# A change to a kernel

A Trainium2 kernel in raw Bass. Each change is traced through the code before it is run; then its result is given, and at the end why.

## The inputs

From the reference program:

~~~python
D_MODEL = 1024
BATCH = 1
SEQ = 512
DEPTH = 2
DEC_BATCH = 8
DEC_SEQ = 1
PAST_LEN = 4096
PAGE_SIZE = 128
N_MIXERS = 2
N_RET_LAYERS = (DEPTH + N_MIXERS - 1) // N_MIXERS
N_GDN_LAYERS = DEPTH // N_MIXERS
RET_HEADS = 4
RET_DK = D_MODEL // RET_HEADS
RET_DV = 2 * RET_DK
RET_IN = 2 * RET_HEADS * RET_DK + 2 * RET_HEADS * RET_DV
RET_CHUNK = 64
ROPE_BASE = 10000.0
GDN_HEADS = 8
GDN_DK = 128
GDN_DV = 128
GDN_QKV = GDN_HEADS * (2 * GDN_DK + GDN_DV)
GDN_IN = GDN_QKV + GDN_HEADS * GDN_DV + 2 * GDN_HEADS
CONV_W = 4
GDN_CHUNK = 64
D_FF = 2816
EPS = 1e-6
kernel_name = 'retention_gdn_macaron_decode_step'
_drawn_inputs = setup_inputs
def setup_inputs(seed: int = 0) -> dict:
    key = jax.random.key(seed)
    ks = jax.random.split(key, 17)
    f32 = jnp.float32
    def nrm(k, shape, scale):
        return jax.random.normal(k, shape, f32) * scale
    x_prompt = nrm(ks[0], (BATCH, SEQ, D_MODEL), 1.0)
    x_sample = nrm(ks[1], (DEC_BATCH, DEC_SEQ, D_MODEL), 1.0)
    state_ret = nrm(ks[2], (N_RET_LAYERS, DEC_BATCH, RET_HEADS, RET_DK, RET_DV), 1.0)
    state_gdn = nrm(ks[3], (N_GDN_LAYERS, DEC_BATCH, GDN_HEADS, GDN_DK, GDN_DV), 0.5)
    state_gdn_conv = nrm(ks[4], (N_GDN_LAYERS, DEC_BATCH, CONV_W - 1, GDN_QKV), 1.0)
    norm_g = 1.0 + nrm(ks[5], (DEPTH, 3, D_MODEL), 0.05)
    ffn_gu = nrm(ks[6], (DEPTH, 2, D_MODEL, 2 * D_FF), D_MODEL ** -0.5)
    ffn_down = nrm(ks[7], (DEPTH, 2, D_FF, D_MODEL), D_FF ** -0.5)
    ret_w_in = nrm(ks[8], (N_RET_LAYERS, D_MODEL, RET_IN), D_MODEL ** -0.5)
    ret_w_out = nrm(ks[9], (N_RET_LAYERS, RET_HEADS * RET_DV, D_MODEL), (RET_HEADS * RET_DV) ** -0.5)
    gdn_w_in = nrm(ks[10], (N_GDN_LAYERS, D_MODEL, GDN_IN), D_MODEL ** -0.5)
    gdn_conv_w = nrm(ks[11], (N_GDN_LAYERS, CONV_W, GDN_QKV), CONV_W ** -0.5)
    gdn_a_log = jnp.log(jax.random.uniform(ks[12], (N_GDN_LAYERS, GDN_HEADS), f32, 1.0, 16.0))
    dt = jnp.exp(jax.random.uniform(ks[13], (N_GDN_LAYERS, GDN_HEADS), f32, math.log(1e-3), math.log(1e-1)))
    gdn_dt_bias = dt + jnp.log(-jnp.expm1(-dt))
    gdn_norm_w = 1.0 + nrm(ks[14], (N_GDN_LAYERS, GDN_DV), 0.05)
    gdn_w_out = nrm(ks[15], (N_GDN_LAYERS, GDN_HEADS * GDN_DV, D_MODEL), (GDN_HEADS * GDN_DV) ** -0.5)
    final_g = 1.0 + nrm(ks[16], (D_MODEL,), 0.05)
    return {'x_prompt': x_prompt, 'x_sample': x_sample, 'state_ret': state_ret, 'state_gdn': state_gdn,
            'state_gdn_conv': state_gdn_conv, 'norm_g': norm_g, 'ffn_gu': ffn_gu, 'ffn_down': ffn_down,
            'ret_w_in': ret_w_in, 'ret_w_out': ret_w_out, 'gdn_w_in': gdn_w_in, 'gdn_conv_w': gdn_conv_w,
            'gdn_a_log': gdn_a_log, 'gdn_dt_bias': gdn_dt_bias, 'gdn_norm_w': gdn_norm_w,
            'gdn_w_out': gdn_w_out, 'final_g': final_g}
def setup_inputs(seed=0):
    import zlib
    import numpy as np
    out = dict(_drawn_inputs(seed))
    spreads = {}
    factors = {'gdn_norm_w': 2.707}
    for name, (base, spread) in spreads.items():
        noise = np.random.default_rng([zlib.crc32(name.encode()), seed]).standard_normal(out[name].shape)
        drawn = base * np.exp(spread * noise) if base else spread * noise
        out[name] = __import__('jax').numpy.asarray(drawn.astype(out[name].dtype))
    for name, factor in factors.items():
        out[name] = (out[name] * factor).astype(out[name].dtype)
    return out
~~~

## The kernel

This version passes the check below. Parts that the changes do not touch are left out, as marked.

~~~python
from contextlib import ExitStack
import concourse.bass as bass
from concourse import mybir
F32 = mybir.dt.float32
F32R = mybir.dt.float32r
ALU = mybir.AluOpType
ACT = mybir.ActivationFunctionType
P = 128
D, SEQ, DEC = 1024, 512, 8
KT = D // P
NTOK = SEQ + DEC
HALF = NTOK // 2
# ... lines 13 to 16 left out
RH, RK, RV = 4, 256, 512
RET_SCALE = RK ** -0.5
RING = 4
LOW = 32
Y_PARTS = ((0, 4), (4, 6), (6, 8))
class Steps:
    def __init__(self, names):
        self.names, self.seen = names.split(), 0
    def __call__(self, name, turn):
        return turn * len(self.names) + self.names.index(name) + 1
    def did(self, name):
# ... lines 28 to 40 stand in the diff
GH, GG, GC, LV = 8, 4, 4, 6
# ... lines 42 to 49 left out
def pairs(before, level, late, samples=None, early={}):
    out = []
    for p in range(2):
        both = (2 * p, 2 * p + 1)
# ... lines 54 to 64 left out
        for group in late:
            out += [f"{n}.{c}" for c in both for n in group.split()]
    return " ".join(out)
# ... lines 68 to 74 stand in the diff
SPREAD_AFTER = {12: [0], 13: [1, 2, 3], 14: [4, 5, 6, 7]}
GDN_T = Steps(" ".join([
    "ct", " ".join((f"cs{TURN_AFTER[n]} " if n in TURN_AFTER else "") + (f"ln{LENGTH_AFTER[n]} " if n in LENGTH_AFTER else "")
                   + " ".join(f"bc{m}" for m in SPREAD_AFTER.get(n, [])) for n in range(16)),
    pairs(["br kt vt kk", "qk mt"], ["t", "a b"], ["u wk", "w o s"],
# ... lines 80 to 90 stand in the diff
    "sz", each(4, "nsq"), "nrt", each(4, "hi")]))
GDN_P = Steps(" ".join([
# ... lines 93 to 114 left out
    slot, unit, part = 0, KT, KT
    for n, ph in enumerate(phases):
        ph.slot0, ph.unit0, ph.part0 = slot, unit, part
        slot, unit = slot + ph.slots, unit + ph.units
# ... lines 119 to 131 left out
def build(nc, a, outs):
    with ExitStack() as ctx:
        def sb(name, shape, dt=F32, stack=ctx):
            return stack.enter_context(nc.sbuf_tensor(name, shape, dt))
        def sem(name):
            return ctx.enter_context(nc.semaphore(name))
# ... lines 138 to 143 left out
        ident = sb("ident", [P, P])
# ... lines 145 to 148 left out
        ssq = sb("ssq", [P, NTOK])
        sq = sb("sq", [P, 2, NTOK])
        rinv = sb("rinv", [P, NTOK])
        ps = ctx.enter_context(nc.psum_tensor("ps", [P, 8, 512], F32))
# ... lines 153 to 159 left out
        parts_done = sem("parts_done")
# ... lines 161 to 177 left out
        act_held, pool_held = sem("act_held"), sem("pool_held")
# ... lines 179 to 181 left out
        ret_t, ret_v, ret_a, ret_p = sem("ret_t"), sem("ret_v"), sem("ret_a"), sem("ret_p")
        head_landed = sem("head_landed")
        s_landed = [sem(f"s_landed{n}") for n in range(RING)]
        s_stored = [sem(f"s_stored{n}") for n in range(RING)]
        s_out_stored = sem("s_out_stored")
        pre_landed = sem("pre_landed")
# ... lines 188 to 191 left out
        g_landed = [sem(f"g_landed{n}") for n in range(RING)]
# ... lines 193 to 198 stand in the diff
        phases = plan()
        def heads(ap):
            return ap.rearrange("p (h o) -> p h o", o=1).broadcast_to([P, ap.shape[1], P])
# ... lines 202 to 206 left out
            return t[:].rearrange("p h n -> p (h n)")
# ... lines 208 to 214 stand in the diff
            xin = sb("xin", [P, 4, D], stack=st)
            xin_s = sb("xin_s", [DEC, D], stack=st)
        with ExitStack() as st:
            rq = sb("rq", [P, 2, NTOK], stack=st)
            rk = sb("rk", [P, 2, NTOK], stack=st)
            rv = sb("rv", [P, 4, NTOK], stack=st)
            rg = sb("rg", [P, 4, NTOK], stack=st)
            ro = sb("ro", [P, 4, SEQ], stack=st)
            vtok = sb("vtok", [P, 4, RV], stack=st)
            vst = sb("vst", [LOW + DEC, RV], F32R, stack=st)
            pick = sb("pick", [LOW + DEC, DEC], F32R, stack=st)
            pick_in = sb("pick_in", [LOW + DEC, DEC], stack=st)
            head_c = sb("head_c", [P, SEQ + 5], stack=st)
# ... lines 228 to 231 left out
            osum = sb("osum", [P, SEQ], stack=st)
            rinv_o = sb("rinv_o", [P, SEQ], stack=st)
            s_out = sb("s_out", [P, 2, RV], stack=st)
            s_ring = sb("s_ring", [P, RING, 2, RV], stack=st)
            o_s = sb("o_s", [P, 4, DEC], stack=st)
            osq_s = sb("osq_s", [P, 4, DEC], stack=st)
            rinv_s = sb("rinv_s", [P, DEC], stack=st)
            yh = sb("yh", [P, 4, NTOK], F32R, stack=st)
            with ExitStack() as scores:
                ktok = sb("ktok", [P, 4, RK], stack=scores)
                pt = sb("pt", [P, 1280], stack=scores)
            yl = sb("yl", [P, 4, NTOK], F32R, stack=st)
        with ExitStack() as st:
            with ExitStack() as sc:
                sb("gdn_below", [P, GDN_WORDS], stack=sc)
                gcon = sb("gcon", [P, 3 * P + 7 * P + DEC], stack=sc)
                a_log = sb("a_log", [P, GH], stack=sc)
                dt_b = sb("dt_b", [P, GH], stack=sc)
                norm_w = sb("norm_w", [P, 1], stack=sc)
# ... lines 251 to 260 stand in the diff
            gz = sb("gz", [P, GG, NTOK], stack=st)
# ... lines 262 to 266 left out
            ba = sb("ba", [P, 5, 2 * GH], stack=st)
            bcol = sb("bcol", [P, 4, GH], stack=st)
# ... lines 269 to 273 left out
            eab = sb("eab", [P, 2, GH, DEC], stack=st)
            with ExitStack() as sc:
                ba_rows = sb("ba_rows", [2 * GH, NTOK], stack=sc)
                roots = sb("roots", [GH, NTOK], stack=sc)
                c_old = sb("c_old", [P, 12 * 3 * DEC], stack=sc)
                uu = sb("uu", [P, 2, U_LEN], stack=sc)
# ... lines 280 to 285 stand in the diff
                for ch in chain:
                    ch["dd"], ch["wk"] = ch["u"], ch["lb"]
            with ExitStack() as sc:
                gyh = sb("gyh", [P, GG, NTOK], F32R, stack=sc)
# ... lines 290 to 297 stand in the diff
        levels = [gcon[:, (3 + n) * P:(4 + n) * P] for n in range(7)]
        smask = gcon[:, 10 * P:10 * P + DEC]
        with ExitStack() as st:
# ... lines 301 to 378 left out
        def _(pool):
# ... lines 380 to 394 left out
            def ret_body(ph, h):
                def state(dram, b):
                    return dram[b, bass.ds(h, 1)].rearrange("h p t e -> p (h t) e")
                first = isinstance(h, int) and h == 0
                if not first:
                    pool.wait_ge(ret_v, RET_V("k23", h - 1))
                    pool.wait_ge(ret_a, RET_A("g7", h - 1))
                pool.sem_inc(pool_held, 1)
                pool.dma_start(head_c[:], a["c_head"][bass.ds(h, 1)].rearrange("h p n -> (h p) n")).then_inc(head_landed, 16)
                for b in range(RING):
                    if not first:
                        pool.wait_ge(s_stored[b], 32 * h)
# ... lines 407 to 414 stand in the diff
                        pool.sem_inc(pool_held, 1)
                        nc.gpsimd.tensor_copy(osum[:], osq[:, 0, :]).then_inc(ret_p, RET_P.did("sum0"))
# ... lines 417 to 442 stand in the diff
                nc.gpsimd.memset(eps_q[:], EPS).then_inc(eps_set, 1)
                pool.wait_ge(eps_set, 3)
                nc.gpsimd.memset(one_col[:, GH - 1:GH], 1.0).then_inc(eps_set, 1)
                nc.gpsimd.memset(scale_q[0:GG, :], float(P)).then_inc(eps_set, 1)
                nc.gpsimd.memset(eps_q[0:GG, :], EPS * P).then_inc(eps_set, 1)
            def gdn_body(ph, g):
                T, V, A, Q = GDN_T, GDN_V, GDN_A, GDN_P
                h0 = g * GG
                def state(dram, b):
                    return dram[0, b, h0:h0 + GG].rearrange("h p e -> p h e")
# ... lines 453 to 458 stand in the diff
                    pool.dma_start(g_ring[:, b], state(a["state_gdn"], b)).then_inc(g_landed[b], 16)
                pool.wait_ge(gdn_a, A("cse2", g))
# ... lines 461 to 465 left out
                for p in range(2):
                    both = [(2 * p + x_, chain[x_]) for x_ in range(2)]
# ... lines 468 to 488 left out
                    for b in range(GC * p, GC * p + GC):
                        pool.wait_ge(gdn_v, V(f"sn{b}", g))
                        pool.dma_start(state(outs[6], b), g_ring[:, b % RING]).then_inc(g_stored[b % RING], 16)
                    if p == 0:
                        for b in range(RING):
                            pool.wait_ge(g_stored[b], 32 * g + 16)
# ... lines 495 to 500 stand in the diff
                if ph.kind == "gdn":
# ... lines 502 to 524 left out
        def _(pe):
# ... lines 526 to 557 left out
            def ret_body(ph, h):
# ... lines 559 to 597 left out
                pe.wait_ge(ret_v, RET_V("k01", h))
                turn_k(2, "k23")
                pe.wait_ge(ret_v, RET_V("k23", h))
                turn_v(3)
                pe.wait_ge(ret_a, RET_A("v3", h))
                for e in range(4):
# ... lines 604 to 616 stand in the diff
                        m_ = nc.tensor.matmul(ps[:, 4 + t, :], ktok[:, jb, t * P:(t + 1) * P], vtok[:, jb, :],
                                              start=jb == 0, stop=jb == 3)
                    m_.then_inc(ret_t, RET_T.did(f"s{t}"))
# ... lines 620 to 633 stand in the diff
                    pe.wait_ge(ret_v, RET_V(f"d{b}", h))
                    for e in range(4):
# ... lines 636 to 675 stand in the diff
                    pe.wait_ge(acc_free, ph.unit0 + RET_UNITS * h + 12 + n - 1)
                    products(n, 0, 3, n * P, 4 * P, yh, yl, 0, True, False)
                pe.wait_ge(ret_v, RET_V("yl", h))
# ... lines 679 to 699 left out
            def in_products(q, s, paired, g, steps=range(KT)):
                for t in steps:
                    c = 2 * P * t
                    cols = slice(c + g, c + 2 * P, 2) if paired else slice(c + g * P, c + (g + 1) * P)
                    hi_w, lo_w = wh[:, s, cols], wl[:, s, cols]
                    for n, (w_, v) in enumerate(((hi_w, xh), (hi_w, xl), (lo_w, xh))):
                        for h in range(2):
                            m_ = nc.tensor.matmul(ps[:, 2 * q + h, 0:HALF], w_, v[:, t, h * HALF:(h + 1) * HALF],
# ... lines 708 to 714 stand in the diff
                    for t in range(KT):
                        m_ = nc.tensor.matmul(ps[0:2 * GH, 4 + h, 0:HALF], wba[:, t, :], x[:, t, h * HALF:(h + 1) * HALF],
                                              start=t == 0, stop=t == KT - 1)
                m_.then_inc(pre_t, PRE_T.did("ba"))
# ... lines 719 to 728 left out
                    nc.tensor.matmul(ps[:, 6, 128:160], ut, a_tok, start=True, stop=True).then_inc(pre_t, PRE_T.did("bcol"))
# ... lines 730 to 734 left out
            def gdn_body(ph, g):
                T, V, A, Q = GDN_T, GDN_V, GDN_A, GDN_P
                h0 = g * GG
                def v(name):
                    pe.wait_ge(gdn_v, V(name, g))
                def act_(name):
                    pe.wait_ge(gdn_a, A(name, g))
                def did(m_, name):
                    m_.then_inc(gdn_t, T.did(name))
# ... lines 744 to 748 left out
                def lengths(n):
                    act_(f"sq{n}")
                    if n == 0:
                        pe.wait_ge(eps_set, 6)
                        pe.wait_ge(pre_v, PRE_V("bf", 0))
                    for h in range(2):
                        m_ = nc.tensor.matmul(ps[0:GH, 4 + h, 0:HALF], gather(n), sq[:, n % 2, h * HALF:(h + 1) * HALF],
                                              start=n == 0, stop=n == 7)
# ... lines 757 to 769 stand in the diff
                    pe.wait_ge(ssq_root, ph.norm)
                pe.wait_ge(c_landed, 16 * (g + 1))
                if g:
                    pe.wait_ge(gdn_v, GDN_V("yz3", g - 1))
# ... lines 774 to 776 left out
                def unit(n):
# ... lines 778 to 890 left out
                for h in range(GG):
                    act_(f"nsq{h}")
                    for q in range(2):
# ... lines 894 to 905 stand in the diff
# ... lines 906 to 974 left out
        def _(act):
# ... lines 976 to 996 left out
            def ret_body(ph, h, last):
                def split_next(j):
                    if not (last and j == RET_SLOTS - 1 and not ph.next_cols):
                        cols = ph.next_cols if last and j == RET_SLOTS - 1 else ph.cols
                        split(ph, ph.slot0 + RET_SLOTS * h + j + 1, (j + 1) % 2, cols,
                              ph.part0 + RET_UNITS * h + RET_SLOT_DONE[j])
                first = isinstance(h, int) and h == 0
                for j in range(4):
# ... lines 1005 to 1010 stand in the diff
                act.wait_ge(ret_t, RET_T("vs", h))
                if first:
                    act.wait_ge(vst_zero, 1)
                nc.scalar.activation(vst[0:DEC, :], ps[0:DEC, 7, :], ACT.Copy).then_inc(ret_a, RET_A.did("vs"))
                for e in range(4):
                    act.wait_ge(ret_t, RET_T(f"o{e}", h))
# ... lines 1017 to 1023 left out
                for t in range(2):
                    act.wait_ge(ret_t, RET_T(f"s{t}", h))
                    nc.scalar.activation(s_out[:, t, :], ps[:, 4 + t, :], ACT.Copy).then_inc(ret_a, RET_A.did(f"s{t}"))
# ... lines 1027 to 1038 stand in the diff
                            .then_inc(ret_a, RET_A.did("rs"))
# ... lines 1040 to 1045 stand in the diff
                for n in range(KT):
                    if n == 3:
                        split_next(7)
# ... lines 1049 to 1063 left out
            def gdn_body(ph, g, last):
                T, V, A, Q = GDN_T, GDN_V, GDN_A, GDN_P
                def split_next(j):
                    cols = ph.next_cols if last and j == GDN_SLOTS - 1 else ph.cols
                    split(ph, ph.slot0 + GDN_SLOTS * g + j + 1, (j + 1) % 2, cols, ph.part0 + GDN_UNITS * g + GDN_SLOT_DONE[j])
                def t_(name):
                    act.wait_ge(gdn_t, T(name, g))
                def v(name):
                    act.wait_ge(gdn_v, V(name, g))
# ... lines 1073 to 1209 left out
        def _(dve):
# ... lines 1211 to 1232 left out
            def ret_body(ph, h, last):
                def split_next(j):
                    if not (last and j == RET_SLOTS - 1 and not ph.next_cols):
                        cols = ph.next_cols if last and j == RET_SLOTS - 1 else ph.cols
                        split(ph, ph.slot0 + RET_SLOTS * h + j + 1, (j + 1) % 2, cols)
# ... lines 1238 to 1242 left out
                V, A, T = RET_V, RET_A, RET_T
# ... lines 1244 to 1273 left out
                nc.vector.tensor_tensor(pt[:, 0:512], ps[:, 4, :], head_c[:, 0:512], ALU.mult).then_inc(ret_v, V.did("pt0"))
                dve.wait_ge(ret_t, T("p1", h))
                nc.vector.tensor_tensor(pt[:, 512:896], ps[:, 5, 0:384], head_c[:, 0:384], ALU.mult).then_inc(ret_v, V.did("pt1"))
                dve.wait_ge(ret_t, T("p23", h))
                nc.vector.tensor_tensor(pt[:, 896:1152], ps[:, 6, 0:256], head_c[:, 0:256], ALU.mult)
                nc.vector.tensor_tensor(pt[:, 1152:1280], ps[:, 6, 256:384], head_c[:, 0:128], ALU.mult).then_inc(ret_v, V.did("pt23"))
                for name, c in (("k01", 0), ("k23", 2)):
                    dve.wait_ge(ret_t, T(name, h))
                    for n in range(2):
                        m_ = nc.vector.tensor_scalar(ktok[:, c + n, :], ps[:, 7, n * RK:(n + 1) * RK],
                                                     head_c[:, SEQ + c + n:SEQ + c + n + 1], None, ALU.mult)
                    m_.then_inc(ret_v, V.did(name))
# ... lines 1286 to 1300 stand in the diff
                        if b >= RING:
                            dve.wait_ge(ret_t, T(f"q{b - RING}", h))
# ... lines 1303 to 1309 left out
                def update_two(b):
                    for n in range(2):
                        update(b + n)
# ... lines 1313 to 1318 stand in the diff
                    nc.vector.tensor_copy(yh[:, e, SEQ:NTOK], o_s[:, e, :]).then_inc(ret_v, V.did(high))
                def sample_low(e, high, low):
# ... lines 1321 to 1327 stand in the diff
                    if g == 3:
                        dve.wait_ge(ret_t, T("q7", h))
# ... lines 1330 to 1334 left out
                        dve.wait_ge(ret_v, V("rs", h))
# ... lines 1336 to 1338 left out
                        sample_outputs(slice(0, 3), "ys2", "yh2")
# ... lines 1340 to 1347 stand in the diff
                    if g == 3:
                        sample_outputs(slice(3, 4), "ys", "yh")
                    dve.wait_ge(ret_a, A(f"hi{g}", h))
# ... lines 1351 to 1364 left out
            def pre_did(m_, name):
                m_.then_inc(pre_v, PRE_V.did(name))
# ... lines 1367 to 1377 stand in the diff
            def gdn_pre_after(n):
                did, v = pre_did, pre_own
                each_block = lambda t: t[:].rearrange("p (o h) -> p o h", o=1).broadcast_to([P, 5, GH])
# ... lines 1381 to 1383 left out
                    pre_did(nc.vector.tensor_tensor(halves(ba_rows[:]), ps[0:2 * GH, 4:6, 0:HALF], halves(rinv[0:2 * GH, :]), ALU.mult), "bf")
                if n == 2:
                    dve.wait_ge(pre_t, PRE_T("tb", 0))
                    did(nc.vector.tensor_copy(ba[:].rearrange("p c n -> p (c n)"), ps[:, 6, 0:80]), "ba")
# ... lines 1388 to 1401 left out
                    did(nc.vector.tensor_scalar(p_, w_, 1.0 / 17, None, ALU.mult), "p0")
# ... lines 1403 to 1411 left out
                    did(nc.vector.tensor_scalar(y_, y_, 0.0, None, ALU.max), "sp")
# ... lines 1413 to 1420 left out
                    did(nc.vector.tensor_copy(tok(bcol), ps[:, 6, 128:160]), "bcol")
                    v("bcol")
                    did(nc.vector.tensor_copy(tok(cdrep), ps[:, 6, 160:192]), "cdl")
                    v("cdl")
                    did(nc.vector.tensor_tensor(kdcol[:], cdrep[:], bcol[:], ALU.subtract), "kd")
                if n == 7:
                    dve.wait_ge(pre_a, PRE_A("ea", 0))
                    did(nc.vector.tensor_tensor(bebcol[:], ebcol[:], small[:, 6, 0:4, :], ALU.mult), "beb")
# ... lines 1429 to 1433 left out
                    did(nc.vector.tensor_copy(eab[:].rearrange("p a h b -> p (a h b)"), ps[:, 6, 256:384]), "eab")
                    v("eab")
            def gdn_body(ph, g, last):
                T, V, A, Q = GDN_T, GDN_V, GDN_A, GDN_P
                h0 = g * GG
                def split_next(j):
                    cols = ph.next_cols if last and j == GDN_SLOTS - 1 else ph.cols
                    split(ph, ph.slot0 + GDN_SLOTS * g + j + 1, (j + 1) % 2, cols)
                def t_(name):
                    dve.wait_ge(gdn_t, T(name, g))
                def v(name):
                    dve.wait_ge(gdn_v, V(name, g))
                def act_(name):
                    dve.wait_ge(gdn_a, A(name, g))
                def did(m_, name):
                    m_.then_inc(gdn_v, V.did(name))
# ... lines 1450 to 1456 left out
                for n in range(12):
# ... lines 1458 to 1482 left out
                        gdn_pre_after(n)
# ... lines 1484 to 1489 stand in the diff
                for n in range(3):
                    if n % 2 == 0:
                        split_next(6 + n // 2)
# ... lines 1493 to 1528 left out
                for p in range(2):
# ... lines 1530 to 1556 left out
                            m_ = nc.vector.scalar_tensor_tensor(ch["d1"][:, h, :], by_head(bb + 3)[:, h, :], small[:, 6, c, h0 + h:h0 + h + 1],
                                                                ch["d1"][:, h, :], ALU.mult, ALU.mult)
# ... lines 1559 to 1583 left out
                    for c, bb, ch in both:
# ... lines 1585 to 1589 left out
# ... lines 1590 to 1595 stand in the diff
# ... lines 1596 to 1684 left out
    pick = np.zeros((LOW + DEC, DEC), f)
    for b in range(DEC):
        pick[b, b] = pick[LOW + b, b] = 1
# ... lines 1688 to 1715 left out
def kernel(**inputs):
# ... lines 1717 to 1728 left out
    for i, (shape, dtype) in enumerate(_OUTS):
        outs.append(nc.dram_tensor(f"out_{i}_dram", shape, _mybir.dt.from_np(_np.dtype(dtype)), kind="ExternalOutput").ap())
# ... lines 1731 to 1733 left out
~~~

## The check

Each version is built for the chip and then run in the instruction-level simulator with its race detector on. The run must end, and the outputs must be finite and agree with the reference within bounds. A version can fail by a data race, a semaphore race, a deadlock, NaN or inf, wrong values, a read of memory that it has not written, or a refusal by the build. The simulator fills memory that was never written with NaN and refuses most reads of bytes that still belong to an earlier tile. The race detector takes semaphore waits and drains, with what follows from them, as order. Queue order serves between TensorE's matmuls and transposes, except in the row-tile case below; on another engine it does not order a compute instruction's write after an earlier compute instruction's read, whatever the distance. It also counts as data races, when nothing orders them, two engines on one PSUM bank and 32-partition quadrant, reads included; two matmuls from different row tiles of one tiling mode into one bank and quadrant; and two Pool instructions in which different Q7 cores both read or both write the same 16 partitions, the cores being counted from each operand's start partition. A wait on an engine's compute instruction covers its earlier compute instructions. Most reads of SBUF or PSUM bytes last written under another tensor's name are refused, padding included.

## Change 1, to the kernel above

~~~diff
--- before.py
+++ after.py
@@ -28,13 +28,13 @@
         assert self.names[self.seen % len(self.names)] == name, (name, self.names[self.seen % len(self.names)])
         self.seen += 1
         return 1
-RET_T = Steps("p0 p1 p23 k01 v0 v1 v2 k23 v3 vs o0 o1 o2 o3 s0 s1 n "
-              "b0 b1 b2 b3 q0 q1 b4 b5 q2 q3 b6 b7 q4 q5 q6 q7 ns")
-RET_V = Steps("q k pt0 pt1 pt23 k01 k23 vlo ro u0 w0 u1 w1 c0 c1 d0 d1 on0 u2 w2 u3 w3 c2 c3 d2 d3 y0 lo0 "
-              "on1 u4 w4 u5 w5 c4 c5 d4 d5 y1 lo1 on2 u6 w6 u7 w7 c6 c7 d6 d7 y2 lo2 on3 "
+RET_T = Steps("p0 p1 p23 k01 v0 v1 v2 k23 v3 vs o0 o1 b0 b1 o2 b2 b3 o3 s0 s1 n "
+              "b4 b5 q0 q1 q2 q3 b6 b7 q4 q5 q6 q7 ns")
+RET_V = Steps("q k pt0 pt1 pt23 k01 k23 vlo u0 w0 u1 w1 c0 c1 d0 d1 u2 w2 u3 w3 c2 c3 d2 d3 ro "
+              "on0 u4 w4 u5 w5 c4 c5 d4 d5 y0 lo0 on1 u6 w6 u7 w7 c6 c7 d6 d7 y1 lo1 on2 y2 lo2 on3 "
               "os ossq rs osn ys2 yh2 yl2 y3 ys yh lo3 yl")
-RET_A = Steps("v0 v1 v2 v3 vs o0 sq0 o1 sq1 o2 sq2 o3 sq3 s0 s1 root "
-              "g0 g1 g2 g3 silu0 hi0 g4 g5 silu1 hi1 g6 g7 silu2 hi2 rs silu3 hi3")
+RET_A = Steps("g0 g1 g2 g3 v0 v1 v2 v3 vs o0 sq0 o1 sq1 o2 sq2 o3 sq3 s0 s1 root "
+              "g4 g5 silu0 hi0 g6 g7 silu1 hi1 silu2 hi2 rs silu3 hi3")
 RET_P = Steps("sum0 sum1 sum2 sum3")
 RET_UNITS, RET_SLOTS = 20, 8
 RET_SLOT_DONE = [0, 2, 4, 6, 8, 10, 12, 16, 20]
@@ -68,7 +68,7 @@
 def each(n, *names):
     return " ".join(f"{m}{i}" for i in range(n) for m in names)
 PRE_T = Steps("cw ba tb bcol blast smp")
-PRE_V = Steps("wg cw bf ba y m d di z w p0 p1 p2 p3 p4 p5 p6 l r sp a bcol cdl kd beb sma smb eab")
+PRE_V = Steps("wg cw pk bf ba y m d di z w p0 p1 p2 p3 p4 p5 p6 l r sp a bcol cdl kd beb sma smb eab")
 PRE_A = Steps("e na beta ebc cd kd ea")
 TURN_AFTER = {n: n - 1 for n in range(1, 13)}
 LENGTH_AFTER = {n: n - 2 for n in range(2, 10)}
@@ -80,11 +80,11 @@
           early={3: (0,), 5: (2,)}, samples={1: ("r", (), ""), 2: ("", (0, 1), "wr"), 3: ("", (1,), "os"), 4: ("", (2, 3), "wr"), 5: ("", (3,), "os")}),
     each(4, "nn"), each(4, "nb")]))
 GDN_V = Steps(" ".join([
-    "uz s0", each(11, "ux", "ca", "cb", "cc", "cd"), "ri ux11 ca11 cb11 cc11 cd11", each(8, "dq"),
+    "uz s0", each(11, "ux", "ca", "cb", "cc", "cd"), "ri rh rl ux11 ca11 cb11 cc11 cd11", each(8, "dq"),
     pairs(["aut", "dd kb kd vb n2", "L l0 m0", "pt qd"], ["a b"], ["W S"],
           {1: ("wa wb wc", (0, 1), "dg"), 2: ("", (0, 1), "kw sn"), 3: ("", (0, 1, 2, 3), "oz"), 4: ("", (2, 3), "kw sn"),
            5: ("", (2, 3), "oz")}).replace("oz2 oz3", "dg2 dg3", 1).replace("oz6 oz7", "dg6 dg7", 1),
-    "rn y0 yz0 y1 yz1 lo0 y2 yz2 lo1 y3 yz3 lo2 lo3"]))
+    "rn rnh rnl y0 yz0 y1 yz1 lo0 y2 yz2 lo1 y3 yz3 lo2 lo3"]))
 GDN_A = Steps(" ".join([
     "ctc", each(4, "si", "sq"), "si4 cse0 sq4 si5 sq5 si6 sq6 si7 sq7 si8 cse1 si9 rt si10 si11 cse2",
     pairs(["eb d1", "d2", "mt"], ["z", "t"], ["u wk", "oc"]),
@@ -193,6 +193,7 @@
         g_stored = [sem(f"g_stored{n}") for n in range(RING)]
         gs_stored = sem("gs_stored")
         eps_set = sem("eps_set")
+        rst_zero = sem("rst_zero")
         softplus_ready = sem("softplus_ready")
         y_ready, y_turned, y_out = sem("y_ready"), sem("y_turned"), sem("y_out")
         y_stored = sem("y_stored")
@@ -208,7 +209,7 @@
         def gather(n):
             return one_col[:, GH - 1 - n:2 * GH - 1 - n]
         def spread(n):
-            return ident[0:GH, n:n + 1].broadcast_to([GH, P])
+            return gpick[:, n:n + 1].broadcast_to([LOW + GH, P])
         def by_head(bank, n=P):
             return ps[:, bank, 0:GG * n].rearrange("p (h n) -> p h n", h=GG)
         with ExitStack() as st:
@@ -251,10 +252,12 @@
                 eps_q = sb("eps_q", [GH, 1], stack=sc)
                 scale_q = sb("scale_q", [GH, 1], stack=sc)
                 one_col = sb("one_col", [P, 2 * GH - 1], stack=sc)
+                gpick = sb("gpick", [LOW + GH, GH], F32R, stack=sc)
             with ExitStack() as sc:
                 sb("ffn_below", [P, FFN_WORDS], stack=sc)
                 wba = sb("wba", [P, KT, 2 * GH], stack=sc)
                 conv_rows = sb("conv_rows", [TAPS * 3 * GH, P], stack=sc)
+                gpick_in = sb("gpick_in", [LOW + GH, GH], stack=sc)
             gq = sb("gq", [P, GG, NTOK], stack=st)
             gk = sb("gk", [P, GG, NTOK], stack=st)
             gv = sb("gv", [P, GG, NTOK], stack=st)
@@ -280,6 +283,7 @@
                 cv = sb("cv", [P, 2, C_LEN], stack=sc)
                 c_in = sb("c_in", [DEC * 3, 3, GG * P], stack=sc)
                 c_out = sb("c_out", [TAIL, 3, GG * P], stack=sc)
+                rst = sb("rst", [LOW + GH, NTOK], F32R, stack=sc)
             with ExitStack() as sc:
                 names = "d1 d2 eb kb kd vb m mt t1 la lb u".split()
                 chain = [{n: sb(f"{n}_{x_}", [P, GG, P], stack=sc) for n in names} for x_ in range(2)]
@@ -290,8 +294,11 @@
                 gyl = sb("gyl", [P, GG, NTOK], F32R, stack=sc)
                 gsq = sb("gsq", [P, 4, NTOK], stack=sc)
                 roots_o = sb("roots_o", [GH, NTOK], stack=sc)
+                rst_o = sb("rst_o", [LOW + GH, NTOK], F32R, stack=sc)
         def weighed(b):
             return (sq[:, 0, 0:RV], sq[:, 1, 0:RV], ssq[:, 0:RV], osum[:])[b % RING]
+        def value_bank(b):
+            return b if b < RING else 4 + b % 2
         wt = ssq[:, 0:GG * DEC].rearrange("p (h b) -> p h b", h=GG)
         dg = [sq[:, n, 0:GG * P].rearrange("p (h n) -> p h n", h=GG) for n in range(2)]
         ut, negup, biglo = (gcon[:, n * P:(n + 1) * P] for n in range(3))
@@ -407,8 +414,15 @@
                         pool.wait_ge(ret_t, RET_T(f"q{b + RING}", h - 1))
                     pool.sem_inc(pool_held, 1)
                     pool.dma_start(s_ring[:, b], state(ret_in, b)).then_inc(s_landed[b], 16)
+                def store(b):
+                    pool.wait_ge(ret_v, RET_V(f"w{b}", h))
+                    pool.sem_inc(pool_held, 1)
+                    pool.dma_start(state(ret_new, b), s_ring[:, b % RING]).then_inc(s_stored[b % RING], 16)
                 for e in range(4):
                     pool.wait_ge(ret_a, RET_A(f"sq{e}", h))
+                    if e >= 2:
+                        for b in (2 * e - 4, 2 * e - 3):
+                            store(b)
                     if e == 0:
                         if not first:
                             pool.wait_ge(ret_t, RET_T("n", h - 1))
@@ -417,26 +431,23 @@
                     else:
                         pool.wait_ge(ret_p, RET_P(f"sum{e - 1}", h))
                         nc.gpsimd.tensor_tensor(osum[:], osum[:], osq[:, e % 2, :], ALU.add).then_inc(ret_p, RET_P.did(f"sum{e}"))
+                for c in range(RING):
+                    pool.wait_ge(s_stored[c], 32 * h + 16)
+                    pool.wait_ge(ret_v, RET_V(f"d{c}", h))
+                    pool.sem_inc(pool_held, 1)
+                    pool.dma_start(s_ring[:, c], state(ret_in, c + RING)).then_inc(s_landed[c], 16)
                 pool.wait_ge(ret_a, RET_A("s1", h))
                 pool.sem_inc(pool_held, 1)
                 pool.dma_start(ret_last[bass.ds(h, 1)].rearrange("h p t e -> p (h t) e"), s_out[:]).then_inc(s_out_stored, 16)
-                for b in range(DEC):
-                    pool.wait_ge(ret_v, RET_V(f"w{b}", h))
-                    pool.sem_inc(pool_held, 1)
-                    pool.dma_start(state(ret_new, b), s_ring[:, b % RING]).then_inc(s_stored[b % RING], 16)
-                    c = b - 1
-                    if c >= 0 and c + RING < DEC:
-                        pool.wait_ge(s_stored[c], 32 * h + 16)
-                        pool.wait_ge(ret_v, RET_V(f"d{c}", h))
-                        pool.sem_inc(pool_held, 1)
-                        pool.dma_start(s_ring[:, c], state(ret_in, c + RING)).then_inc(s_landed[c], 16)
+                for b in range(RING, DEC):
+                    store(b)
             def gdn_consts():
                 def row(src, n):
                     return src.rearrange("(o n) -> o n", o=1).broadcast_to([P, n])
                 for dst, src in ((gcon[:], a["c_gdn"]), (wba[:], a["gdn_w_in"][0].rearrange("(t p) n -> p t n", p=P)[:, :, 4 * D:4 * D + 16]),
                                  (conv_rows[:], a["gdn_conv_w"][0].rearrange("j (t p) -> (j t) p", p=P)),
                                  (a_log[:], row(a["gdn_a_log"][0], GH)), (dt_b[:], row(a["gdn_dt_bias"][0], GH)),
-                                 (norm_w[:], a["gdn_norm_w"].rearrange("o (p n) -> (o p) n", n=1))):
+                                 (norm_w[:], a["gdn_norm_w"].rearrange("o (p n) -> (o p) n", n=1)), (gpick_in[:], a["c_pick"])):
                     pool.dma_start(dst, src).then_inc(pre_landed, 16)
                 nc.gpsimd.memset(one_col[:], 0.0).then_inc(eps_set, 1)
                 nc.gpsimd.memset(scale_q[:], 1.0).then_inc(eps_set, 1)
@@ -453,6 +464,7 @@
                 pool.wait_ge(parts_done, ph.part0 + GDN_UNITS * g)
                 c_src = a["state_gdn_conv"][0].rearrange("b j (y n) -> (b j) y n", y=3)[:, :, h0 * P:(h0 + GG) * P]
                 pool.dma_start(c_in[:], c_src).then_inc(c_landed, 16)
+                nc.gpsimd.memset(rst[:].bitcast(F32), 0.0).then_inc(rst_zero, 1)
                 for b in range(RING):
                     if g:
                         pool.wait_ge(g_stored[b], 32 * g)
@@ -495,6 +507,7 @@
                             pool.wait_ge(gdn_t, T(f"os{b}", g))
                             pool.dma_start(g_ring[:, b], state(a["state_gdn"], b + RING)).then_inc(g_landed[b], 16)
                 pool.wait_ge(gdn_v, V("S.3", g))
+                nc.gpsimd.memset(rst_o[:].bitcast(F32), 0.0).then_inc(rst_zero, 1)
                 pool.dma_start(outs[3][0, 0, h0:h0 + GG].rearrange("h p e -> p h e"), gs[:]).then_inc(gs_stored, 16)
             sum_squares(0)
             for ph in phases:
@@ -604,13 +617,24 @@
                     m_ = nc.tensor.transpose(ps[0:DEC, 7, e * P:(e + 1) * P], rv[:, e, SEQ:NTOK], ident[:])
                 m_.then_inc(ret_t, RET_T.did("vs"))
                 pe.wait_ge(ret_a, RET_A("vs", h))
+                def value(b):
+                    if b == 0:
+                        pe.wait_ge(ret_v, RET_V("vlo", h))
+                    elif b in (4, 5):
+                        pe.wait_ge(ret_a, RET_A(f"s{b - 4}", h))
+                    elif b in (6, 7):
+                        pe.wait_ge(ret_v, RET_V(f"w{b - 2}", h))
+                    both = pick[:, b:b + 1].broadcast_to([LOW + DEC, P])
+                    nc.tensor.matmul(ps[:, value_bank(b), :], both, vst[:], start=True, stop=True)\
+                        .then_inc(ret_t, RET_T.did(f"b{b}"))
                 for e in range(4):
-                    if e == 3:
-                        pe.wait_ge(ret_v, RET_V("vlo", h))
                     for jb in range(4):
                         m_ = nc.tensor.matmul(ps[:, 4 + e, jb * P:SEQ], vtok[:, jb, e * P:(e + 1) * P],
                                               pt[:, off[jb]:off[jb] + SEQ - P * jb], start=jb == 0, stop=jb == 3)
                     m_.then_inc(ret_t, RET_T.did(f"o{e}"))
+                    if e in (1, 2):
+                        value(2 * e - 2)
+                        value(2 * e - 1)
                 for t in range(2):
                     pe.wait_ge(ret_a, RET_A(f"sq{t}", h))
                     for jb in range(4):
@@ -620,14 +644,6 @@
                 pe.wait_ge(ret_p, RET_P("sum3", h))
                 pe.wait_ge(ret_a, RET_A("sq2", h))
                 nc.tensor.matmul(ps[:, 6, :], ones[:], osum[:], start=True, stop=True).then_inc(ret_t, RET_T.did("n"))
-                def value(b):
-                    if b < 2:
-                        pe.wait_ge(ret_a, RET_A(f"s{b}", h))
-                    else:
-                        pe.wait_ge(ret_v, RET_V(f"w{b - 2}", h))
-                    both = pick[:, b:b + 1].broadcast_to([LOW + DEC, P])
-                    nc.tensor.matmul(ps[:, 4 + b % 2, :], both, vst[:], start=True, stop=True)\
-                        .then_inc(ret_t, RET_T.did(f"b{b}"))
                 def query(b):
                     if b == 0:
                         pe.wait_ge(ret_a, RET_A("sq3", h))
@@ -636,40 +652,44 @@
                         m_ = nc.tensor.matmul(ps[:, 7, e * DEC + b:e * DEC + b + 1], weighed(b)[:, e * P:(e + 1) * P],
                                               ones[:, 0:1], start=True, stop=True)
                     m_.then_inc(ret_t, RET_T.did(f"q{b}"))
-                value(0)
-                value(1)
+                value(4)
+                value(5)
                 for g in range(4):
                     if g % 2 == 0:
                         slot(4 + g // 2)
                     pe.wait_ge(acc_free, ph.unit0 + RET_UNITS * h + 8 + g - 1)
+                    if g < 2:
+                        pe.wait_ge(ret_v, RET_V(f"w{2 * g + 1}", h))
                     unit = (g % 2, (4 + g // 2) % 2, False, g % 2)
                     if g == 0:
-                        in_products(*unit).then_inc(parts_done, 1)
-                    elif g < 3:
                         in_products(*unit, range(0, 2))
-                        query(2 * g - 2)
+                        query(0)
+                        query(1)
                         in_products(*unit, range(2, 5))
-                        query(2 * g - 1)
+                        query(2)
+                        query(3)
+                        in_products(*unit, range(5, KT)).then_inc(parts_done, 1)
+                    elif g == 1:
+                        in_products(*unit, range(0, 5))
+                        value(6)
+                        value(7)
+                        in_products(*unit, range(5, KT)).then_inc(parts_done, 1)
+                    elif g == 2:
+                        in_products(*unit, range(0, 2))
+                        query(4)
+                        query(5)
+                        in_products(*unit, range(2, 5))
+                        query(6)
+                        query(7)
                         in_products(*unit, range(5, KT)).then_inc(parts_done, 1)
                     else:
-                        in_products(*unit, range(0, 2))
-                        query(4)
-                        in_products(*unit, range(2, 4))
-                        query(5)
-                        in_products(*unit, range(4, 5))
-                        query(6)
-                        in_products(*unit, range(5, 6))
-                        query(7)
-                        in_products(*unit, range(6, 7))
+                        in_products(*unit, range(0, 6))
                         pe.wait_ge(ret_v, RET_V("ossq", h))
                         pe.wait_ge(ret_a, RET_A("root", h))
                         for e in range(4):
                             m_ = nc.tensor.matmul(ps[:, 6, 0:DEC], ones[:], osq_s[:, e, :], start=e == 0, stop=e == 3)
                         m_.then_inc(ret_t, RET_T.did("ns"))
-                        in_products(*unit, range(7, KT)).then_inc(parts_done, 1)
-                    if g < 3:
-                        value(2 * g + 2)
-                        value(2 * g + 3)
+                        in_products(*unit, range(6, KT)).then_inc(parts_done, 1)
                 slot(6)
                 pe.wait_ge(ret_v, RET_V("yl2", h))
                 for n in range(2):
@@ -708,7 +728,7 @@
                                                   start=t == 0 and n == 0, stop=t == KT - 1 and n == 2)
                 return m_
             def gdn_pre(ph):
-                pe.wait_ge(pre_landed, 96)
+                pe.wait_ge(pre_landed, 112)
                 nc.tensor.transpose(ps[:, 4, 0:96], conv_rows[:, :], ident[0:96, 0:96]).then_inc(pre_t, PRE_T.did("cw"))
                 pe.wait_ge(pre_v, PRE_V("cw", 0))
                 for h in range(2):
@@ -757,13 +777,13 @@
                     did(m_, f"ln{n}")
                 def spread_out(n):
                     if n == 0:
-                        v("ri")
+                        v("rl")
                     if n == 1:
                         act_("cse2")
                     if n >= 2:
                         v(f"dq{n - 2}")
                     for h in range(2):
-                        m_ = nc.tensor.matmul(ps[:, 4 + 2 * (n % 2) + h, 0:HALF], spread(n), roots[:, h * HALF:(h + 1) * HALF],
+                        m_ = nc.tensor.matmul(ps[:, 4 + 2 * (n % 2) + h, 0:HALF], spread(n), rst[:, h * HALF:(h + 1) * HALF],
                                               start=True, stop=True)
                     did(m_, f"bc{n}")
                 if g == 0:
@@ -894,12 +914,12 @@
                         m_ = nc.tensor.matmul(ps[0:GH, 2 + q, 0:HALF], gather(h), gsq[:, h, q * HALF:(q + 1) * HALF],
                                               start=h == 0, stop=h == GG - 1)
                     did(m_, f"nn{h}")
-                v("rn")
+                v("rnl")
                 for h in range(GG):
                     if h >= 2:
                         v(f"y{h - 2}")
                     for q in range(2):
-                        m_ = nc.tensor.matmul(ps[:, 4 + 2 * (h % 2) + q, 0:HALF], spread(h), roots_o[:, q * HALF:(q + 1) * HALF],
+                        m_ = nc.tensor.matmul(ps[:, 4 + 2 * (h % 2) + q, 0:HALF], spread(h), rst_o[:, q * HALF:(q + 1) * HALF],
                                               start=True, stop=True)
                     did(m_, f"nb{h}")
                 slot0, unit0 = ph.slot0 + GDN_SLOTS * g + 8, ph.unit0 + GDN_UNITS * g + 16
@@ -1005,6 +1025,13 @@
                     split_next(j)
                     if first and j == 0:
                         root_of(ph.norm - 1)
+                def decay(b):
+                    act.wait_ge(s_landed[b % RING], 32 * h + 16 * (b // RING) + 16)
+                    nc.scalar.activation(s_ring[:, b % RING], s_ring[:, b % RING], ACT.Copy, scale=head_c[:, SEQ + 4:SEQ + 5])\
+                        .then_inc(ret_a, RET_A.did(f"g{b}"))
+                act.wait_ge(head_landed, 16 * h + 16)
+                for b in range(RING):
+                    decay(b)
                 for c in range(4):
                     act.wait_ge(ret_t, RET_T(f"v{c}", h))
                     nc.scalar.activation(vtok[:, c, :], ps[:, 4 + c, :], ACT.Copy).then_inc(ret_a, RET_A.did(f"v{c}"))
@@ -1027,12 +1054,9 @@
                 act.wait_ge(ret_t, RET_T("n", h))
                 nc.scalar.activation(rinv_o[:], ps[:, 6, :], ACT.Sqrt, scale=1.0 / RV, bias=eps[:, 0:1])\
                     .then_inc(ret_a, RET_A.did("root"))
-                act.wait_ge(head_landed, 16 * h + 16)
                 for g in range(4):
-                    for b in ((0, 1, 2, 3), (4, 5), (6, 7), ())[g]:
-                        act.wait_ge(s_landed[b % RING], 32 * h + 16 * (b // RING) + 16)
-                        nc.scalar.activation(s_ring[:, b % RING], s_ring[:, b % RING], ACT.Copy, scale=head_c[:, SEQ + 4:SEQ + 5])\
-                            .then_inc(ret_a, RET_A.did(f"g{b}"))
+                    for b in ((4, 5), (6, 7), (), ())[g]:
+                        decay(b)
                     if g == 3:
                         act.wait_ge(ret_t, RET_T("ns", h))
                         nc.scalar.activation(rinv_s[:], ps[:, 6, 0:DEC], ACT.Sqrt, scale=1.0 / RV, bias=eps[:, 0:1])\
@@ -1040,6 +1064,8 @@
                     act.wait_ge(acc_free, ph.unit0 + RET_UNITS * h + 8 + g + 1)
                     nc.scalar.activation(rg[:, g, :], rg[:, g, :], ACT.Silu).then_inc(ret_a, RET_A.did(f"silu{g}"))
                     act.wait_ge(ret_v, RET_V(f"y{g}", h))
+                    if g == 0:
+                        act.wait_ge(ret_t, RET_T("q3", h))
                     nc.scalar.activation(yh[:, g, 0:SEQ], ro[:, g, :], ACT.Copy).then_inc(ret_a, RET_A.did(f"hi{g}"))
                     if g % 2 == 1:
                         split_next(5 + g // 2)
@@ -1286,15 +1312,12 @@
                 dve.wait_ge(ret_a, A("vs", h))
                 nc.vector.tensor_tensor(vst[LOW:LOW + DEC, :], ps[0:DEC, 7, :], vst[0:DEC, :].bitcast(F32), ALU.subtract)\
                     .then_inc(ret_v, V.did("vlo"))
-                split_next(4)
-                dve.wait_ge(ret_a, A("root", h))
-                nc.vector.reciprocal(rinv_o[:], rinv_o[:]).then_inc(ret_v, V.did("ro"))
                 def update(b):
                     dve.wait_ge(ret_t, T(f"b{b}", h))
                     dve.wait_ge(ret_a, A(f"g{b}", h))
                     for t, name in ((0, "u"), (1, "w")):
                         st_ = s_ring[:, b % RING, t, :]
-                        nc.vector.scalar_tensor_tensor(st_, ps[:, 4 + b % 2, :], rk[:, t, SEQ + b:SEQ + b + 1], st_,
+                        nc.vector.scalar_tensor_tensor(st_, ps[:, value_bank(b), :], rk[:, t, SEQ + b:SEQ + b + 1], st_,
                                                        ALU.mult, ALU.add).then_inc(ret_v, V.did(f"{name}{b}"))
                 def weigh(b, half):
                     if half == 0:
@@ -1313,6 +1336,11 @@
                     for half in range(2):
                         for n in range(2):
                             weigh(b + n, half)
+                update_two(0)
+                update_two(2)
+                split_next(4)
+                dve.wait_ge(ret_a, A("root", h))
+                nc.vector.reciprocal(rinv_o[:], rinv_o[:]).then_inc(ret_v, V.did("ro"))
                 def sample_outputs(e, gated, high):
                     nc.vector.tensor_tensor(o_s[:, e, :], o_s[:, e, :], rg[:, e, SEQ:NTOK], ALU.mult).then_inc(ret_v, V.did(gated))
                     dve.wait_ge(ret_v, V(gated, h))
@@ -1321,7 +1349,6 @@
                     dve.wait_ge(ret_v, V(high, h))
                     nc.vector.tensor_tensor(yl[:, e, SEQ:NTOK], o_s[:, e, :], yh[:, e, SEQ:NTOK].bitcast(F32), ALU.subtract)\
                         .then_inc(ret_v, V.did(low))
-                update_two(0)
                 for g in range(4):
                     dve.wait_ge(ret_v, V("ro", h))
                     nc.vector.tensor_tensor(ro[:, g, :], ro[:, g, :], rinv_o[:], ALU.mult).then_inc(ret_v, V.did(f"on{g}"))
@@ -1340,8 +1367,8 @@
                         sample_low(slice(0, 3), "yh2", "yl2")
                     arrived(8 + g)
                     nc.vector.tensor_tensor(halves(rg[:, g, :]), pair(g), halves(rinv[:]), ALU.mult).then_inc(acc_free, 1)
-                    if g < 3:
-                        update_two(2 * g + 2)
+                    if g < 2:
+                        update_two(2 * g + 4)
                     dve.wait_ge(ret_a, A(f"silu{g}", h))
                     dve.wait_ge(ret_v, V(f"on{g}", h))
                     nc.vector.tensor_tensor(ro[:, g, :], ro[:, g, :], rg[:, g, 0:SEQ], ALU.mult).then_inc(ret_v, V.did(f"y{g}"))
@@ -1367,11 +1394,12 @@
             def pre_own(name):
                 dve.wait_ge(pre_v, PRE_V(name, 0))
             def gdn_pre(ph):
-                dve.wait_ge(pre_landed, 96)
+                dve.wait_ge(pre_landed, 112)
                 own = gains[:, KT * (ph.norm - 1):KT * ph.norm].rearrange("p (t o) -> p t o", o=1)
                 pre_did(nc.vector.tensor_tensor(wba[:], wba[:], own.broadcast_to([P, KT, 2 * GH]), ALU.mult), "wg")
                 dve.wait_ge(pre_t, PRE_T("cw", 0))
                 pre_did(nc.vector.tensor_copy(conv_w[:].rearrange("p j t -> p (j t)"), ps[:, 4, 0:96]), "cw")
+                pre_did(nc.vector.tensor_copy(gpick[:], gpick_in[:]), "pk")
                 dve.wait_ge(ssq_root, ph.norm)
                 nc.vector.reciprocal(rinv[:], rinv[:]).then_inc(ssq_inv, 1)
                 dve.wait_ge(ssq_inv, ph.norm)
@@ -1484,6 +1512,11 @@
                     if n == 10:
                         act_("rt")
                         did(nc.vector.reciprocal(roots[:], roots[:]), "ri")
+                        v("ri")
+                        dve.wait_ge(rst_zero, 2 * g + 1)
+                        did(nc.vector.tensor_copy(rst[0:GH, :], roots[:]), "rh")
+                        v("rh")
+                        did(nc.vector.tensor_tensor(rst[LOW:LOW + GH, :], roots[:], rst[0:GH, :].bitcast(F32), ALU.subtract), "rl")
                 def gate_unit(n):
                     dve.wait_ge(parts_done, ph.part0 + GDN_UNITS * g + 12 + n + 1)
                     nc.vector.tensor_tensor(halves(gz[:, n, :]), pair(n), halves(rinv[:]), ALU.mult).then_inc(acc_free, 1)
@@ -1590,6 +1623,11 @@
                         did(tt(gs[:], gs2[:], by_head(bb + 2), ALU.add), f"S.{c}")
                 act_("nrt")
                 did(nc.vector.reciprocal(roots_o[:], roots_o[:]), "rn")
+                v("rn")
+                dve.wait_ge(rst_zero, 2 * g + 2)
+                did(nc.vector.tensor_copy(rst_o[0:GH, :], roots_o[:]), "rnh")
+                v("rnh")
+                did(nc.vector.tensor_tensor(rst_o[LOW:LOW + GH, :], roots_o[:], rst_o[0:GH, :].bitcast(F32), ALU.subtract), "rnl")
                 act_("sz")
                 for h in range(GG):
                     t_(f"nb{h}")
~~~

### Trace

1. The hunks, in order.
- `RET_T`, `RET_V`, `RET_A`: b0-b3 move among o1-o3, u0..d3 move before ro, and g0-g3 move first.
- `PRE_V` gains pk. `GDN_V` gains rh, rl, rnh, rnl.
- New semaphore `rst_zero`. `spread` reads `gpick`.
- New tensors `gpick` [40,8] F32R, `gpick_in`, `rst` and `rst_o` [40,520] F32R. New `value_bank`: 0..3, then 4 and 5.
- Pool retention: stores 0..3 move inside the sum loop, the reloads follow it, and stores 4..7 come last.
- Pool GDN: a seventh load on `pre_landed`, and two memsets on `rst_zero`.
- PE retention: values 0..3 go among the o groups into banks 0..3, values 4..7 into banks 4 and 5, and the queries are regrouped. PE GDN: waits of 112, rl and rnl, with new moving operands.
- ACT: decays 0..3 come first, and there is a q3 wait before hi0.
- DVE: `update_two(0)` and `update_two(2)` come before the root wait, and the g loop does 4 and 6. GDN: pk, hi/lo splits of the roots.

2. Step order of `RET_T`. PE issues o0, o1, b0, b1, o2, b2, b3, o3, s0, s1, n, b4, b5. Then g=0 gives q0..q3, g=1 gives b6 b7, g=2 gives q4..q7, and g=3 gives ns. That equals the new string. `RET_A`: decays g0..g3, then v0..v3; g4 g5 at g=0, g6 g7 at g=1, none later. It matches. `RET_V`: two pairs before ro, then on0, pair 4, y0, lo0, on1, pair 6. It matches.

3. Are banks 0..3 free for values 0..3? They hold accumulators q=0 (banks 0,1) and q=1 (banks 2,3). `value(0)` waits for vlo, a DVE step behind the evacuation of v, since the vs transposes read `rv[:, e, SEQ:NTOK]`. The following products use q = g % 2. At g=0 PE waits for w1, so DVE has read banks 0 and 1; at g=1 it waits for w3, so banks 2 and 3 are read. For banks 4 and 5, `value(4)` waits for s0, `value(5)` for s1, `value(6)` for w4 and `value(7)` for w5. No bank conflict here.

4. Can the moved Pool stores deadlock? At e=2 Pool waits for sq2, then w0 and w1; at e=3 for w2 and w3. DVE's w3 needs b3 (PE, after o2) and g3 (ACT, before v0). Neither needs sum2 or sum3. `n` needs sum3, which needs w3, and DVE reaches w3 before it waits for root. There is no cycle. Reload c waits for `s_stored[c]` at 32h+16 and for d{c}, and update(4) comes after ro and on0 on DVE, so that also proceeds.

5. Where do the weighed rows of samples 0..3 go? `return (sq[:, 0, 0:RV], sq[:, 1, 0:RV], ssq[:, 0:RV], osum[:])[b % RING]`, so sample 3 goes to `osum`. Before the change, `update_two(2)` stood in the g loop, after `dve.wait_ge(ret_a, A("root", h))`. root follows ACT's wait on n, and n is the PE matmul that reads `osum[:]`, itself behind sum3. That chain put c3 and d3 after every use of `osum` as the sum of squares.

6. Does anything replace that chain? DVE now runs `update_two(0)`, `update_two(2)`, `split_next(4)`, and only then the root wait. The waits before c3 are b3, g3, and whatever `weigh` has. The printed part of `weigh` is `if b >= RING: dve.wait_ge(ret_t, T(f"q{b - RING}", h))`, which is false for b=3. The rest of `weigh` is left out and unchanged by the diff; nothing printed waits for sum3 or n there.

7. The other side, for h=0. Pool at e=0 writes `osum` with `tensor_copy(osum[:], osq[:, 0, :])`; e=1 and e=2 add to it. At e=3 Pool waits for sq3, issues store(2) and store(3) behind w2 and w3, waits for sum2, and does `tensor_tensor(osum[:], osum[:], osq[:, 1, :], ALU.add)`. DVE issues c3 just after w3, with `osum` as output. w3 releases both: Pool's read and write of `osum` for sum3, and DVE's c3 and d3 writes. No wait orders sum3 against c3 in either direction. PE's n then reads `osum` behind sum3 and sq2 only, also unordered with c3 and d3. ACT's q3 wait stands before hi0 and does nothing here. This is a race in each head: two engines write the same 512 words on 128 partitions. If c3 lands first, n sums weighed state rows into the norm; if sum3 lands after d3, q3 is wrong.

8. Samples 0..2 go to `sq` and `ssq`. Head users of those in retention are not printed; the queries wait for the d steps and samples 4..7 wait for q0..q3. No second finding.

9. GDN new operands. `rst` and `gpick` are both F32R, K=40, moving width 260. rl writes partitions 32..39 from two inputs that both start at partition 0, so the Trainium skill's rule about two SBUF inputs in different quadrants is kept. Rows 8..31 come from the memset over all 40 partitions. DVE waits for `rst_zero` at 2g+1, PE waits for rl: 1 and 3, then 2 and 4 for `rst_o`. The four Pool increments per two groups match. DVE waits for ri and rh before reading its own results.

10. Aliasing. `rst` at g=1 covers bytes of the previous group's third scope; Pool has waited for `parts_done` at part0 + GDN_UNITS, behind PE's nb matmuls and thus behind rnl. The `rst_o` memset waits for S.3, after DVE's chain reads. `gpick` is written by pk before rl, and PE reads it after rl. The word offsets and `GDN_WORDS` are left out; `rst` and `rst_o` sit in scopes far smaller than the 24 chain tensors of 512 words, so the top does not grow by them.

11. `pre_landed` now totals 7 × 16 = 112, and both printed waits ask for 112. Any wait in left out lines cannot be judged.

12. Weighing. The names, banks, counts and GDN splits close. The `osum` collision of step 7 is on every head, whatever the schedule, since no order exists between sum3 (and n) and c3 or d3. Wrong values could follow from the same fault, but the race detector should meet it first. The remaining doubt is the left out body of `weigh`. The forecast is a data race on `osum` between Pool's sum, or PE's norm matmul, and DVE's weighing of sample 3.

Verdict before the run: it fails with a data race (chance of passing: 6 in 100).

### Result

The version failed with a data race.

~~~text
RaceCondition: Single-core race (core 0)
WRITE(osum) without proper synchronization with prior op WRITE(osum) which is Pool instruction #37, but this WRITE is only synchronized with Pool instructions through #25.
Prior Instruction I-684 :  PL TensorTensor wait:S[ret_p]>=2 out=[dt.float32@osum_set:[[512, 128], [1, 512]]] in=[dt.float32@osum_set:[[512, 128], [1, 512]], dt.float32@rot_set:[[1040, 128], [1, 512]]] op=AluOpType.add  update:S[ret_p]++1
Current Instruction I-14242 : DVE TensorScalarPtr wait:S[ret_v]>=19 out=[dt.float32@osum_set:[[512, 128], [1, 512]]] in=[dt.float32@s_ring_set+3072:[[4096, 128], [1, 512]], dt.float32@rq_set+515:[[1040, 128], [1, 1]]] op0=AluOpType.mult reverse0=False op1=AluOpType.bypass reverse1=False apply_transpose=False is_tensor_scalar_addr=False is_scalar_tensor_tensor=False is_tensor_tensor_scan=False negate_second_output=False  update:S[ret_v]++1
~~~

## Trying a fix

Step 7 found it. The DVE write is c3: `ret_v` 19 is u3, `s_ring_set+3072` slot 3. The Pool add waiting for `ret_p` 2 is sum2, one add before the named sum3. One DVE wait for n, behind both, restores the order.

~~~diff
--- before.py
+++ after.py
@@ -1322,4 +1322,6 @@
                 def weigh(b, half):
                     if half == 0:
+                        if b == RING - 1:
+                            dve.wait_ge(ret_t, T("n", h))
                         if b >= RING:
                             dve.wait_ge(ret_t, T(f"q{b - RING}", h))
~~~

n follows sum3 and reads `osum`, so c3 and d3 now come after both. n needs w2 and w3 through Pool's stores, and both precede c3, so no cycle appears. The next head's sum0 is behind q4 to q7 through the state reloads. No count or space changes. The remaining risk is a second fault hidden behind this stop, in the left-out lines or in the new GDN tensors' shared bytes. Chance of passing: 77 in 100.

The patched version passed the check.

The pass confirms that c3 and d3 behind n, and so behind sum2 and sum3, remove the race; it was not run on a chip. The patch cures the fault. It gives up the overlap of sample 3's weighing with the sums and n, and holds d2 and `split_next(4)` too. The wait must stay behind w3, since n needs sum3 and Pool's `store(3)` waits for w3, so ahead of `update_two(2)` it would deadlock.

## Why change 1 failed

The rule comes from the stated check: two accesses of the same bytes on different engines, one of them a write, need an order that follows from semaphore waits or drains. For `osum`, which gathers the prompt's squares and is then lent to sample 3, that order came from the root wait ahead of `update_two(2)`.

A chip would be exposed too: the Trainium skill's overview calls unsynchronized access by independent engines a real hazard, and c3 can spoil the norm sum. Not run.

The trace in hindsight. Steps 5 to 7 decided it. Step 7 is false in "w3 releases both": Pool's `store(3)` waits for w3, but c3 waits for u3. Step 7 also looked only at sum3 and n; the reported pair is sum2 with c3. Step 6 left the unseen body of `weigh` open; the message settles that it holds no wait that covers sum2. Step 8's "No second finding" rested partly on unprinted users of `sq` and `ssq`. Step 10's space remark about the scopes was a guess. Both parts stand unaltered in the patched version, which passed.

To carry over. When a block that uses a borrowed scratch buffer is moved ahead of a wait, list every other user of each buffer it can select, by sample index, and check whether the wait it passed was their only order.
